# A change to a kernel

A Trainium2 kernel in Tile. Each change is traced through the code before it is run; then its result is given, and at the end why.

## The inputs

From the reference program:

~~~python
D_MODEL = 1024
BATCH = 1
SEQ = 1024
DEPTH = 1
DEC_BATCH = 8
DEC_SEQ = 8
PAST_LEN = 8192
PAGE_SIZE = 128
D_MIX = D_MODEL
RWKV_DIM = D_MIX // 2
RWKV_HEAD = 64
RWKV_HEADS = RWKV_DIM // RWKV_HEAD
LRU_DIM = D_MIX // 4
LRU_BLOCKS = 4
LRU_BLOCK = LRU_DIM // LRU_BLOCKS
CONV_W = 4
LRU_C = 8.0
S5_DIM = D_MIX - RWKV_DIM - LRU_DIM
S5_GROUP = 16
S5_GROUPS = S5_DIM // S5_GROUP
S5_STATE = 64
D_IN = 3 * RWKV_DIM + 2 * LRU_DIM + S5_DIM
LORA_DECAY = 64
LORA_A = 64
LORA_MV = 32
LORA_GATE = 160
N_MEM = 256
MEM_HEADS = 4
MEM_HEAD_DIM = D_MODEL // MEM_HEADS
D_FF = -(-8 * D_MODEL // (3 * 256)) * 256
RMS_EPS = 1e-6
GN_EPS = 64e-5
kernel_name = 'hybrid_rwkv7_rglru_s5_decoder'
~~~

The reference program's inputs, by name, type and shape:

~~~text
x_prompt: float32 [1, 1024, 1024]
x_sample: float32 [8, 8, 1024]
mem_prompt: float32 [1, 256, 1024]
state_shift: float32 [1, 8, 1024]
state_wkv: float32 [1, 8, 8, 64, 64]
state_conv: float32 [1, 8, 3, 256]
state_lru: float32 [1, 8, 256]
state_s5_re: float32 [1, 8, 16, 64]
state_s5_im: float32 [1, 8, 16, 64]
cache_mem_k: float32 [1, 8, 256, 4, 256]
cache_mem_v: float32 [1, 8, 256, 4, 256]
norm_mix: float32 [1, 1024]
w_in: float32 [1, 1024, 2304]
w_out: float32 [1, 1024, 1024]
mu_rkv: float32 [1, 1536]
mu_wag: float32 [1, 3, 1024]
mu_v: float32 [0, 1024]
w0: float32 [1, 512]
w1: float32 [1, 1024, 64]
w2: float32 [1, 64, 512]
a0: float32 [1, 512]
a1: float32 [1, 1024, 64]
a2: float32 [1, 64, 512]
v0: float32 [0, 512]
v1: float32 [0, 1024, 32]
v2: float32 [0, 32, 512]
g1: float32 [1, 1024, 160]
g2: float32 [1, 160, 512]
k_k: float32 [1, 512]
k_a: float32 [1, 512]
r_k: float32 [1, 8, 64]
ln_x_w: float32 [1, 512]
ln_x_b: float32 [1, 512]
conv_w: float32 [1, 4, 256]
conv_b: float32 [1, 256]
lru_wa: float32 [1, 4, 64, 64]
lru_ba: float32 [1, 256]
lru_wi: float32 [1, 4, 64, 64]
lru_bi: float32 [1, 256]
lru_lambda: float32 [1, 256]
s5_a_re: float32 [1, 16, 64]
s5_a_im: float32 [1, 16, 64]
s5_log_dt: float32 [1, 16]
s5_b_re: float32 [1, 16, 64, 16]
s5_b_im: float32 [1, 16, 64, 16]
s5_c_re: float32 [1, 16, 16, 64]
s5_c_im: float32 [1, 16, 16, 64]
s5_d: float32 [1, 256]
s5_w_glu: float32 [1, 256, 512]
s5_b_glu: float32 [1, 512]
norm_mem_q: float32 [1, 1024]
norm_mem_kv: float32 [1, 1024]
mem_wq: float32 [1, 1024, 1024]
mem_wk: float32 [1, 1024, 1024]
mem_wv: float32 [1, 1024, 1024]
mem_wo: float32 [1, 1024, 1024]
norm_ffn: float32 [1, 1024]
ffn_w_up: float32 [1, 1024, 5632]
ffn_w_down: float32 [1, 2816, 1024]
norm_final: float32 [1024]
~~~

## The kernel

This version passes the check below. Parts that the changes do not touch are left out, as marked.

~~~python
import math
from contextlib import ExitStack, contextmanager
import concourse.bass as bass
import concourse.tile as tile
from concourse import mybir
F32 = mybir.dt.float32
F32R = mybir.dt.float32r
AF = mybir.ActivationFunctionType
OP = mybir.AluOpType
AX = mybir.AxisListType
NOSYNC = mybir.DependencyInfo(mybir.DependencyClass.NoSync, mybir.DependencyReason.DATA)
P = 128
T = 1088
W = (576, 512)
OFF = (0, 576)
GX = ([(0, 288), (288, 288)], [(0, 512)])
GH = ([(0, 288), (288, 296)], [(0, 256), (256, 256)])
NFF = 22
DECAY = math.exp(-0.5)
CW = 137
VEC = {}
def _vec_layout():
    names = [('norm_mix', 8), ('norm_mem_q', 8), ('norm_mem_kv', 8), ('norm_ffn', 8), ('norm_final', 8),
             ('mu_rkv', 12), ('mu_wag', 24), ('w0', 4), ('a0', 4), ('k_k', 4), ('k_a', 4), ('r_k', 4),
             ('ln_x_w', 4), ('ln_x_b', 4), ('conv_w', 8), ('conv_b', 2), ('lru_ba', 2), ('lru_bi', 2),
             ('lru_lambda', 2), ('s5_b_glu', 4), ('state_lru', 16), ('state_conv', 48)]
    o = 0
    for n, w in names:
        VEC[n] = (o, w)
        o += w
    return o
NV = _vec_layout()
CST = {}
def _cst_layout():
    o = 0
    for n, w in [('ident', 128), ('ones', 128), ('blk', 128), ('mask', 128), ('maskS', 128), ('rmask', 8),
                 ('ident64', 64), ('ident16', 16), ('scan', 576)]:
        CST[n] = (o, w)
        o += w
    return o
NC_ = _cst_layout()
def body(tc, I, O, dbg=None):
    nc = tc.nc
    V, S, G, TE = nc.vector, nc.scalar, nc.gpsimd, nc.tensor
    es = ExitStack()
    DRAM = bass.MemoryType.DRAM
    PSUM = bass.MemoryType.PSUM
    R, L_ = "right", "left"
    def pool(name, stack, side=None, space=None, bufs=1):
        kw = dict(name=name, bufs=bufs)
        if space is not None:
            kw['space'] = space
        if space != DRAM:
            kw['reuse_waits'] = "tile"
        if side is not None:
            kw['side'] = side
        return stack.enter_context(tc.tile_pool(**kw))
    def act(out, in_, f=AF.Copy, **kw):
        return S.activation(out, in_, f, **kw)
    def stt(out, a, s, b, o0, o1):
        return V.scalar_tensor_tensor(out, a, s, b, op0=o0, op1=o1)
    def tt(out, a, b, op, eng=None):
        return (eng or V).tensor_tensor(out, a, b, op=op)
    def ts(out, a, s1, s2=None, o0=OP.mult, o1=None, eng=None):
        if s2 is None:
            return (eng or V).tensor_scalar(out, a, s1, None, op0=o0)
        return (eng or V).tensor_scalar(out, a, s1, s2, op0=o0, op1=o1)
    def f32(ap):
        return ap.bitcast(F32)
    def bc(ap, shape):
        return ap.to_broadcast(shape)
    def sview(ap):
        return ap.rearrange("p (b t) -> p b t", t=9)[:, :, 1:9]
    def bview(ap):
        return ap.rearrange("p (b t) -> p b t", t=8)
# ... lines 76 to 78 left out
    wp = pool("wp", es, bufs=2)
    CT = []
    def load_c(pl, first, last):
        lo, hi = CST[first][0], sum(CST[last])
        t = pl.tile([P, hi - lo], F32, name="C_" + first)
        ld(t, I['cst'][:, lo:hi])
        CT.append((t, lo, hi))
    def c_(n, a=0, b=None):
        o, w = CST[n]
        for t, lo, hi in CT:
            if lo <= o < hi:
                return t[:, o - lo + a:o - lo + (w if b is None else b)]
    def v_(n, i=None, k=1):
        o, w = VEC[n]
        if i is None:
            return vec[:, o:o + w]
        return vec[:, o + i:o + i + k]
    load_c(cst, 'ident', 'ones')
    vec = cst.tile([P, NV], F32, name="vec")
    ld(vec, I['vec'])
    ident, ones = c_('ident'), c_('ones')
    kc = cst.tile([P, 8], F32, name="kc")
# ... lines 101 to 103 left out
    def load_w(ap, shape=(P, 8, P)):
        raw = wp.tile(list(shape), F32, name="wr", tag="wr")
        ld(raw, ap)
        return wsplit(raw, list(shape))
    def wsplit(raw, shape):
        hi = wp.tile(shape, F32R, name="wh", tag="wh")
        lo = wp.tile(shape, F32R, name="wl", tag="wl")
        act(hi, raw)
        tt(lo, raw, f32(hi), OP.subtract, G)
        return hi, lo
    pace = [[], 0, 1]
    def paced(mi):
        if pace[0]:
            if pace[1] == 0:
                tc.add_manual_dep(mi.ins, pace[0].pop(0).ins.name, NOSYNC, reason="pace")
                pace[1] = pace[2]
            pace[1] -= 1
    @contextmanager
    def behind(marks, head, step):
        pace[:] = [list(marks), head, step]
        yield
        pace[:] = [[], 0, 1]
    def mm3(out, w, x, n, first=True, last=True, **kw):
        for k in range(n):
            (wh, wl), (xh, xl) = w(k), x(k)
            paced(TE.matmul(out, wh, xh, start=first and k == 0, stop=False, **kw))
            paced(TE.matmul(out, wh, xl, start=False, stop=False, **kw))
            paced(TE.matmul(out, wl, xh, start=False, stop=last and k == n - 1, **kw))
    def rsq(out, in_, scale, eps):
        act(out, in_, AF.Ln, scale=scale, bias=eps)
        act(out, out, AF.Exp, scale=-0.5)
    def split(hi, lo, src):
        act(hi, src)
        tt(lo, src, f32(hi), OP.subtract)
    yr = [[dram.tile([P, 2, W[hf]], F32, name=f"yr{hf}{gr}") for gr in range(2)] for hf in range(2)]
    yb = [[dram.tile([P, W[hf]], F32, name=f"yb{hf}{m}") for m in range(2)] for hf in range(2)]
    yc_d = [[dram.tile([P, W[hf]], F32, name=f"yc{hf}{m}") for m in range(2)] for hf in range(2)]
    kscr = dram.tile([8, P, 256], F32, name="kscr")
    vscr = dram.tile([2, P, 1024], F32, name="vscr")
    wag_d = [[[dram.tile([P, W[hf]], F32, name=f"wag{hf}{kd}{p}") for p in range(4)] for kd in range(2)] for hf in range(2)]
    g_d = [dram.tile([P, 4, W[hf]], F32, name=f"g{hf}") for hf in range(2)]
    NCH = (9, 8)
    ar_d = [dram.tile([P, 4, NCH[hf], 2, 64], F32, name=f"ar{hf}") for hf in range(2)]
    bk_d = [dram.tile([P, 4, NCH[hf], 2, 64], F32, name=f"bk{hf}") for hf in range(2)]
    v_d = [dram.tile([P, 4, W[hf]], F32, name=f"v{hf}") for hf in range(2)]
    bv_d = [dram.tile([P, 4, W[hf]], F32, name=f"bv{hf}") for hf in range(2)]
# ... lines 150 to 153 left out
    H, RS = [], []
    for hf, hp in ((0, hpA), (1, hpB)):
        w = W[hf] + (8 if hf == 0 else 0) + 1
        H.append((hp.tile([P, 8, w], F32R, name="HH"), hp.tile([P, 8, w], F32R, name="HL")))
        RS.append(hp.tile([P, w], F32, name="RS"))
# ... lines 159 to 164 left out
    def bst():
        return psB.tile([P, 512], F32, name="bs", tag="bs", bufs=1)
    def mmt():
        return psD.tile([P, 512], F32, name="mm", tag="mm", bufs=2)
    def smt():
        return psS.tile([P, 512], F32, name="s5", tag="s5", bufs=5)
    HA, LA = H[0]
    HB, LB = H[1]
    NG = (GH[0], [(0, 256), (256, 256)])
    for t in H[0]:
        act(t[:, :, 0:1], bc(k_zero[:, :, None], [P, 8, 1]))
    def load_x(hf, gi):
# ... lines 177 to 180 left out
        for k in range(0, 8, 4):
            x = mp.tile([P, 4, 296], F32, name="x", bufs=4)[:, :, :n]
# ... lines 183 to 195 left out
    drv = mc.tile([P, 64], F32, name="drv")
# ... lines 197 to 219 left out
    pcs = [mc.tile([P, 4, 16], F32, name="pcs0"), mc.tile([P, 4, 8], F32, name="pcs1")]
    pa = mc.tile([P, 2, 8, 8], F32, name="pa")
    pas = mc.tile([P, 2, 8, 8], F32, name="pas")
    zlast = mc.tile([P, 12], F32, name="zlast")
    xlast = mc.tile([P, 2, 3], F32, name="xlast")
    hlast = mc.tile([P, 2], F32, name="hlast")
    def hx(hf, c0, n, s=0):
        HH, HL = H[hf]
        c = slice(1 + c0 - s, 1 + c0 - s + n)
        return lambda k: (HH[:, k, c], HL[:, k, c])
    def win(hf, w, evac):
        wh, wl = w
        for c0, n in GH[hf]:
            pt = mmt()
            mm3(pt[:, :n], lambda k: (wh[:, k, :], wl[:, k, :]), hx(hf, c0, n), 8)
            evac(c0, n, min(n, 512 - c0), pt[:, :n], RS[hf][:, 1 + c0:1 + c0 + n])
    zw, za, zl, zgh, zgl, zq = (lp.tile([P, T], F32R, name=n) for n in ("zw", "za", "zl", "zgh", "zgl", "zq"))
    lo64, hi64 = slice(0, 64), slice(64, 128)
    act(zq[96:128], bc(k_zero[96:128], [32, T]))
    LW = []
    for i, (a, b, mus) in enumerate(((0, 128, (0, 1)), (128, 256, (2,)), (256, 288, (2,)))):
        w = b - a
        raw = wp.tile([P, 8, P], F32, name="wr", tag="wr")
        ld(raw[:, :, :w], I['lora1'][:, :, a:b])
        lmu = lp.tile([P, 8, P], F32, name="lmu", bufs=2) if i < 2 else raw[:, :, 32:64]
# ... lines 245 to 248 left out
        if i < 2:
            LW.append((raw, lmu))
        else:
            LW.append((raw,))
        if i == 0:
            load_x(0, 0)
    def split_w(i, k):
        src, w = LW[i][k], (64 if i == 2 else P)
        pl, tg = (lp, ("lh", "ll")) if (i, k) == (1, 0) else (wp, ("wh", "wl"))
        hi = pl.tile([P, 8, P], F32R, name="wh", tag=tg[0])
        lo = pl.tile([P, 8, P], F32R, name="wl", tag=tg[1])
        act(hi[:, :, :w], src[:, :, :w])
        tt(lo[:, :, :w], src[:, :, :w], f32(hi[:, :, :w]), OP.subtract, V if (i, k) == (0, 0) else G)
        return hi, lo
    def combine(i, w, hf, c0, n, p0, p1):
        r1 = slice(32, 64) if i == 2 else slice(0, w)
        t, u = (lp.tile([P, 512], F32, name=nm, bufs=nb) for nm, nb in (("lt", 2), ("lu", 1)))
# ... lines 266 to 270 left out
        if n > m:
            views.append((bview(u[:, m:m + 64]), sview(t[:, m:n])))
        for d, s in views:
            if i == 0:
# ... lines 275 to 294 left out
    def low_rank(i, ws, hf, gs):
        pts = [[smt() for _ in gs] for _ in range(2)]
        for s, (wh, wl) in enumerate(ws):
            for pt, (c0, n) in zip(pts[s], gs):
                mm3(pt[:, :n], lambda k: (wh[:, k, :], wl[:, k, :]), hx(hf, c0, n, s), 8)
        for p0, p1, (c0, n) in zip(*pts, gs):
            combine(i, P, hf, c0, n, p0[:, :n], p1[:, :n])
# ... lines 302 to 316 left out
    for hf in range(2):
        low_rank(1, ws1, hf, GH[hf])
    wh, wl = split_w(2, 0)
    for hf in range(2):
        for c0, n in NG[hf]:
            pt = smt()
            s = 2 if c0 else 1
            mm3(pt[:64, :n + 2], lambda k: (wh[:, k, :64], wl[:, k, :64]), hx(hf, c0, n + 2, s), 8)
            combine(2, 32, hf, c0, n, pt[:32, s:n + s], pt[32:64, s - 1:n + s - 1])
    sho = lp.tile([P, 8, 9], F32, name="sho")
# ... lines 327 to 334 left out
    p5 = sp.tile([P, 536], F32, name="p5")
    ld(p5, I['s5p'])
    are, aim, ldt = p5[:, 0:8], p5[:, 8:16], p5[:, 16:24]
    Bre, Bim, Cre, Cim = (p5[:, 24 + 128 * i:152 + 128 * i].rearrange("p (g q) -> p g q", g=8) for i in range(4))
    q5 = sp.tile([P, 96], F32, name="q5")
# ... lines 340 to 352 left out
    def cmul(ore, oim, xr, xi, yr, yi, t, neg=False):
        tt(ore, xr, yr, OP.mult)
        tt(t, xi, yi, OP.mult)
        tt(ore, ore, t, OP.subtract)
        tt(oim, xr, yi, OP.mult)
        tt(t, xi, yr, OP.mult)
        if neg:
            stt(oim, oim, -1.0, t, OP.mult, OP.subtract)
        else:
            tt(oim, oim, t, OP.add)
    pw = sp.tile([P, 2, 9, 8], F32, name="pw")
    tsm = sp.tile([P, 1152], F32, name="tsm")
    def powers(t, i1):
        for d in (1, 2, 4):
            lo, hi = i1, i1 + d
            n = [P, d, 8]
            cmul(t[:, 0, hi:hi + d], t[:, 1, hi:hi + d], t[:, 0, lo:lo + d], t[:, 1, lo:lo + d],
                 bc(t[:, 0, hi - 1:hi], n), bc(t[:, 1, hi - 1:hi], n),
                 tsm[:, :8 * d].rearrange("p (a b) -> p a b", b=8))
# ... lines 372 to 393 left out
    bb = sp.tile([P, 2, 8, 16], F32, name="bb")
# ... lines 395 to 397 left out
    def pwb(ri, n0, n1):
        return bc(pw[:, ri, n0:n1, :].rearrange("p t g -> p g t")[:, :, :, None], [P, 8, n1 - n0, 16])
    wt5 = sp.tile([P, 8, 2, 8, 16], F32, name="wt5", tag="wt5")
# ... lines 401 to 404 left out
    cq = sk.tile([P, 2, 8, 9, 16], F32, name="cq", tag="cq")
# ... lines 406 to 409 left out
    wend = sk.tile([P, 8, 2, P], F32, name="wend", tag="wend")
# ... lines 411 to 416 left out
    ks = sp.tile([16, 16, P], F32, name="ks", tag="wt5")
    dd = sp.tile([16, 16], F32, name="dd")
# ... lines 419 to 434 left out
    ks_d = dram.tile([16, 16, P], F32, name="ks_d")
    ld(ks_d, ks)
    s5c.close()
    l3 = wp.tile([32, 512], F32, name="l3", tag="wr")
    ld(l3, I['lora3'])
    l3s = lp.tile([P, 512], F32R, name="l3s")
# ... lines 441 to 444 left out
    raw = wp.tile([P, 1024], F32, name="wr", tag="wr")
    ld(raw, I['lora2'])
    l2h = lp.tile([P, 1024], F32R, name="l2h")
    l2g, l2w, l2a = (lp.tile([P, 512], F32R, name=n) for n in ("l2g", "l2w", "l2a"))
# ... lines 449 to 453 left out
    for hf in range(2):
        for p in range(4):
            for kind in range(3):
                t = lp.tile([P, W[hf]], F32, name="wag", tag=("lmu", "wag")[(p + kind) % 2], bufs=2)
                for c0, n in GX[hf]:
# ... lines 459 to 466 left out
                    else:
                        m2 = slice(512 + P * p, 512 + P * p + P)
                        mm3(pt[:, :n], lambda k: (l2h[:, m2], l2g[:, m]), lambda k: (zgh[:, cols], zgl[:, cols]), 1, last=False)
                        TE.matmul(pt[:, :n], l3s[:, m], zq[:, cols], start=False, stop=True)
                        V.tensor_copy(t[:, c0:c0 + n], pt[:, :n])
                ld(wag_d[hf][kind][p] if kind < 2 else g_d[hf][:, p, :], t)
    u_d = dram.tile([2, P, 8, CW], F32, name="u_d")
    for m in range(2):
        w = load_w(I['w_in'][16 + m])
        uv = lp.tile([P, 8 * CW], F32, name="us", tag=("lh", "ll")[m]).rearrange("p (s c) -> p s c", s=8)
        G.memset(uv[:, :, 128:129], 0.0)
        for hf in range(2):
            def evac_u(c0, n, k, pt, rs):
                c = c0 // 8 + 64 * hf
                tt(uv[:, :, c:c + k // 8].rearrange("p s c -> p c s"), bview(pt[:, :k]), bview(rs[:, :k]), OP.mult)
                if n > k:
                    tt(uv[:, :, 129:137].rearrange("p s c -> p c s"), sview(pt[:, k:]), sview(rs[:, k:]), OP.mult)
# ... lines 484 to 487 left out
    EB = {'zb': 2, 'z': 2, 'k': 2, 't': 5}
    def e(name, tag="t"):
        return ep.tile([P, 592 if tag == 'zb' else 576], F32, name=name, tag=tag, bufs=EB[tag])
    sp = pool("s5", s5, R)
    toe = sp.tile([P, 16, P], F32, name="toe", tag="toe")
    G.memset(toe, 0.0)
    U = sp.tile([P, 16, CW], F32, name="U", tag="U")
# ... lines 495 to 498 left out
    XX = sp.tile([P, 2, 8, CW], F32, name="XX", tag="x")
    G.memset(XX[:, :, :, 0:1], 0.0)
    ld(XX[:, :, :, 129:137], I['s5x0'])
    wsm = sp.tile([P, 2, 8, 8], F32, name="wsm")
    tsm = sp.tile([P, 512], F32, name="tsm", tag="th", bufs=2)
# ... lines 504 to 513 left out
    XB = XX[:, :, :, 1:129].rearrange("p r g (k j) -> p r g k j", j=8)
    def cmac(dre, dim, xr, xi, yr, yi, t):
        for d, a, b, op in ((dre, xr, yr, OP.add), (dre, xi, yi, OP.subtract), (dim, xr, yi, OP.add), (dim, xi, yr, OP.add)):
            tt(t, a, b, OP.mult)
            tt(d, d, t, op)
    def swap(ap):
        st = ap.ap[1][0]
        return bass.AP(tensor=ap.tensor, offset=ap[:, 1:2].offset, ap=[ap.ap[0], [-st, 2]] + list(ap.ap[2:]))
    def cmac2(d, x, j, t):
        shape = list(d.shape)
        ex = (lambda ap: ap[:, :, :, None]) if len(shape) == 4 else (lambda ap: ap)
        yr, yi = bc(ex(pa[:, 0:1, j]), shape), bc(ex(pas[:, :, j]), shape)
        tt(t, x, yr, OP.mult)
        tt(d, d, t, OP.add)
        tt(t, swap(x), yi, OP.mult)
        tt(d, d, t, OP.add)
# ... lines 530 to 536 left out
    for g in (slice(0, 4), slice(4, 8)):
        tv = sp.tile([P, 512], F32, name="tsm", tag="th", bufs=2)[:, :420].rearrange("p (g k j) -> p g k j", k=15, j=7)
# ... lines 539 to 541 left out
    s5o = sp.tile([P, 2, 8, 9], F32, name="s5o")
# ... lines 543 to 546 left out
    ys = sp.tile([P, 16, CW], F32, name="ys", tag="y")
# ... lines 548 to 561 left out
    y_d = dram.tile([P, 16, CW], F32, name="y_d")
    ld(y_d, ys)
    gw = sk.tile([P, 2, 512], F32, name="gw", tag="wend")
    ld(gw, I['w_glu'])
    gwh = sp.tile([P, 2, 512], F32R, name="gwh", tag="toe")
    gwl = sk.tile([P, 2, 512], F32R, name="gwl", tag="cq")
    act(gwh, gw)
    tt(gwl, gw, f32(gwh), OP.subtract, G)
    yc = sp.tile([P, 2, 8, CW], F32, name="yc", tag="x")
    gh = sp.tile([P, 2, T], F32R, name="gh", tag="U")
    gl = sp.tile([P, 2, T], F32R, name="gl", tag="y")
# ... lines 573 to 578 left out
    for hf in range(2):
        for m in range(2):
            yo = sp.tile([P, W[hf]], F32, name="yo", tag="yo", bufs=2)
            for c0, n in GX[hf]:
                c = slice(OFF[hf] + c0, OFF[hf] + c0 + n)
                pts = []
                for half in (1, 0):
                    pt = smt()
                    o = 256 * half + P * m
                    mm3(pt[:, :n], lambda k: (gwh[:, k, o:o + P], gwl[:, k, o:o + P]),
                        lambda k: (gh[:, k, c], gl[:, k, c]), 2)
                    pts.append(pt)
                th = sp.tile([P, 512], F32, name="th", bufs=2)
                act(th[:, :n], pts[0][:, :n], AF.Tanh, scale=0.5, bias=bgh[:, 2 + m:3 + m])
# ... lines 593 to 597 left out
    OWN = (slice(0, 64), slice(64, 128))
# ... lines 599 to 605 left out
        def ev(c0, n, m, pt, rs):
            tt(zb[:, 1 + c0:1 + c0 + n], pt, rs, OP.mult)
# ... lines 608 to 617 left out
    def blocksum(hf, src, use):
        for c0, n in GX[hf]:
            pt = bst()
            TE.matmul(pt[:, :n], blk, src[:, c0:c0 + n], start=True, stop=True)
            use(slice(c0, c0 + n), pt[:, :n])
    inv_d = [dram.tile([4, 4, 8, 32, 32], F32, name=f"inv_d{hf}") for hf in range(2)]
    inv_e = [dram.tile([4, 4, 8, 32, 32], F32, name=f"inv_e{hf}") for hf in range(2)]
    sd_d = dram.tile([4, P, 8], F32, name="sd_d")
    sd_e = dram.tile([4, P, 8], F32, name="sd_e")
    off_d = [dram.tile([2, 32, 4, 8, 32], F32, name=f"off_d{hf}") for hf in range(2)]
    def rwkv_operands(hf, gr):
        w = W[hf]
        wide = ep.tile([P, 2, 576], F32, name="nr2", bufs=1)
        nr2 = wide[:, :, :w]
        ks_ = []
        for i in range(2):
            p = 2 * gr + i
            k = zmix(hf, 4 + p, "k")
            ks_.append(k)
            rn = e("rn")[:, :w]
            act(rn, k, AF.Square, scale=v_('k_k', p))
            blocksum(hf, rn, lambda c, pt: ts(nr2[:, i, c], pt, 1e-24, o0=OP.max))
        act(nr2, nr2, AF.Ln, scale=2.0 ** 30)
        act(nr2, nr2, AF.Exp, scale=-0.5, bias=k_ln30)
        for i in range(2):
# ... lines 643 to 652 left out
            L = Pt = f
# ... lines 654 to 659 left out
            if hf == 0:
                V.tensor_copy(pcs[0][:, p, 8:16], Pt[:, 519:576:8])
            cv = lambda ap: ap.rearrange("p (c t) -> p c t", t=64)
            stt(ta, ta, 0.5, Pi, OP.mult, OP.mult)
            tt(Pi, k, Pi, OP.mult)
# ... lines 665 to 676 left out
            xa = ep.tile([P, 8, 64], F32, name="xa", bufs=2)
# ... lines 678 to 682 left out
            if hf == 0:
# ... lines 684 to 687 left out
                xs = ep.tile([P, 64], F32, name="xs", bufs=1)
                tt(xs, pt[:, :64], c_('maskS', 0, 64), OP.mult)
                xd = ep.tile([P, 8], F32, name="xd", bufs=1)
# ... lines 691 to 697 left out
            ld(v_d[hf][:, p, :], v)
            blocksum(hf, r, lambda c, pt: tt(r[:, c], pt, v[:, c], OP.mult))
            ld(bv_d[hf][:, p, :], r)
    lruw = mc.tile([P, 2, 2, P], F32, name="lruw")
    ld(lruw, I['lru_w'])
    def lru(hf, m):
        w = W[hf]
        ext = e("ext", "zb")
        exs = ep.tile([P, 8, 11], F32, name="exs", bufs=1)
# ... lines 707 to 711 left out
        def evac_x(c0, n, k, pt, rs):
            tt(ext[:, 3 + c0:3 + c0 + k], pt[:, :k], rs[:, :k], OP.mult)
            if n > k:
                tt(exs[:, :, 3:11], sview(pt[:, k:]), sview(rs[:, k:]), OP.mult)
# ... lines 716 to 731 left out
        xc = xc[:, :w]
        tha, thi, a, t2, mu = (e(n)[:, :w] for n in ("tha", "thi", "a", "t2", "mult"))
        for c0, n in GX[hf]:
            for k, (t, b) in enumerate(((tha, bah), (thi, bih))):
# ... lines 736 to 739 left out
        act(a, tha, AF.Exp, scale=ns, bias=ns)
        act(t2, tha, AF.Tanh, scale=s, bias=s)
        tt(mu, a, a, OP.mult)
        stt(mu, mu, 1.0, t2, OP.add, OP.mult)
        act(mu, mu, AF.Sqrt, bias=k_tiny)
        if not hf:
# ... lines 746 to 748 left out
        t8 = ep.tile([P, 8], F32, name="t8", bufs=1)
# ... lines 750 to 761 left out
        else:
            V.tensor_copy(hlast[:, m:m + 1], hs[:, 511:512])
            ho = ep.tile([P, 8], F32, name="ho", bufs=1)
# ... lines 765 to 767 left out
        def evac_g(c0, n, k, pt, rs):
            tt(gz[:, c0:c0 + k], pt[:, :k], rs[:, :k], OP.mult)
            if n > k:
                tt(bview(gz[:, 512:576]), sview(pt[:, k:]), sview(rs[:, k:]), OP.mult)
# ... lines 772 to 788 left out
    def pct(n="pp"):
        return pc.tile([P, 512], F32, name=n, tag="pp", bufs=PPB)
    def unit_inverse(Xt, Wt, nu, nb):
        Xv = Xt[:nu, :nb * nb].rearrange("p (s t) -> p s t", t=nb)
        Wv = Wt[:nu, :nb * nb].rearrange("p (s t) -> p s t", t=nb)
        G.memset(Wt[:nu, :nb * nb], 0.0)
        G.memset(Wt[:nu, 0:nb * nb:nb + 1], 1.0)
        tm = ip.tile([P, 256], F32, name="tm")
        for j in range(nb - 1, 0, -1):
            n = [nu, j, nb - j]
            tv = tm[:nu, :j * (nb - j)].rearrange("p (s t) -> p s t", s=j)
            tt(tv, bc(Xv[:, 0:j, j:j + 1], n), bc(Wv[:, j:j + 1, j:nb], n), OP.mult)
            tt(Wv[:, 0:j, j:nb], Wv[:, 0:j, j:nb], tv, OP.add)
    def inverse(hf):
        Xu, Wu = (ip.tile([P, 1024], F32, name=n, tag=n) for n in ("Xu", "Wu"))
# ... lines 804 to 806 left out
        WT = iw.tile([P, 4, 8, 64], F32, name="WT", bufs=WTBUF)
        TZ, XO = (ip.tile([P, 4, 8, 32], F32, name=n, tag=t) for n, t in (("TZ", "Xu"), ("XO", "Wu")))
# ... lines 809 to 833 left out
    def sample_inverse():
        Xu, Wu = ip.tile([64, 64], F32, name="Xs"), ip.tile([64, 64], F32, name="Ws")
        ld(Xu, sd_d.rearrange("i (u s) t -> (i u) (s t)", s=8))
        unit_inverse(Xu, Wu, 64, 8)
        ld(sd_e.rearrange("i (u s) t -> (i u) (s t)", s=8), Wu)
        wd = ip.tile([P, 4, 8], F32, name="wd")
        ld(wd, sd_e.rearrange("i p t -> p i t"))
        WT = iw.tile([P, 4, 64], F32, name="WTS")
        for i in range(4):
            tt(WT[:, i].rearrange("p (b t) -> p b t", t=8), bc(wd[:, i, None, :], [P, 8, 8]),
               bc(c_('rmask')[:, :, None], [P, 8, 8]), OP.mult)
        return WT
    state = [None, None]
    RING = 4
    PPB, CHB, WTBUF = 2, 3, 1
    chs_es = ExitStack()
    class Chunks:
        def __init__(self, hf, side):
            self.hf = hf
            self.es = ExitStack()
            self.marks, self.ds = [], []
            if hf == 0:
                Chunks.p = pool("chunks", chs_es, side)
            else:
                self.es = chs_es
        def t(self, shape, name, bufs=1):
            return self.p.tile(shape, F32, name=name, bufs=bufs)
        def prep(self, c0, n):
# ... lines 862 to 872 left out
            for gr in range(2):
                g2 = slice(2 * gr, 2 * gr + 2)
                AR, BK, vt = ARs[:, g2], BKs[:, g2], vts[:, g2]
                XT = t([P, 2, n, 64], "XT", RING)
                SV = t([P, 2, 2, n, 64], "SV", RING)
# ... lines 878 to 881 left out
                for i in range(2):
                    for j in range(n):
                        for h in range(2):
# ... lines 885 to 887 left out
                            if before:
                                tc.add_manual_dep(mi.ins, before.ins.name, NOSYNC, reason="in turn")
# ... lines 890 to 913 left out
                for h in range(2):
                    x = OWN[1 - h]
                    for j in range(n):
                        act(SV[x, :, h, j, :], pv[64 * j:64 * j + 64, :, 64 * h:64 * h + 64])
                out.append(dict(AR=AR, XT=XT, SV=SV, BKt=BKt))
            return out
        def start(self, ds):
            self.carry = [None, None]
            for gr in range(2):
                SV = ds[gr]['SV']
# ... lines 924 to 934 left out
        def chain(self, u, ds, nx, WT):
# ... lines 936 to 938 left out
            for j in range(2):
# ... lines 940 to 942 left out
                def mark(mi):
                    self.marks.append(mi)
                for gr in range(2):
                    AR, SV = ds[gr]['AR'], ds[gr]['SV']
                    ch = self.ctile()
                    chs.append(ch)
                    for i in range(2):
                        for h in range(2):
# ... lines 951 to 954 left out
                    V.tensor_copy(u0, ch[:, 0])
                    u0s.append(u0)
                for gr in range(2):
                    ch, u0, SV, AR = chs[gr], u0s[gr], ds[gr]['SV'], ds[gr]['AR']
# ... lines 959 to 969 left out
                for gr in range(2):
# ... lines 971 to 986 left out
                    else:
                        so = mc.tile([P, 2, 64], F32, name="S", bufs=4)
# ... lines 989 to 1001 left out
        def ctile(self):
            return pc.tile([P, 4, 2, 64], F32, name="ch", tag="ch", bufs=CHB)
        def ytile(self):
            return self.t([P, 2, 2, 256], "Y")
# ... lines 1006 to 1035 left out
        def sample_chain(self, ds, WT):
# ... lines 1037 to 1039 left out
            CH = []
            for gr in range(2):
                AR, SV = ds[gr]['AR'], ds[gr]['SV']
# ... lines 1043 to 1045 left out
                ch = self.ctile()
                CH.append(ch)
                for i in range(2):
                    for h in range(2):
# ... lines 1050 to 1097 left out
        def begin(self):
            self.ds = [self.prep(2 * u, 2) for u in range(2)]
        def run(self, WT):
            if not self.ds:
                self.begin()
            ds = self.ds
            self.start(ds[0])
            for u in range(4):
                self.chain(u, ds[u], ds[u + 1] if u < 3 else None, WT)
                if u < 2:
                    ds.append(self.prep(2 * u + 4, 2))
        def run_sample(self, WS):
            self.sample_chain(self.prep(8, 1), WS)
    X, A_, XP = [None, None], [None, None], [None, None]
    x_d = [dram.tile([P, 8, W[hf]], F32, name=f"x{hf}") for hf in range(2)]
    post = ExitStack()
    def open_post(hf):
        xp = pool(f"x{hf}", post, R)
        XP[hf] = xp
        X[hf] = xp.tile([P, 8, W[hf]], F32, name="X")
        A_[hf] = pool(f"acts{hf}", post, R)
        for k in range(0, 8, 2):
            ld(X[hf][:, k:k + 2], I['xr'][:, k:k + 2, OFF[hf]:OFF[hf] + W[hf]])
    def ax(hf, name):
        return A_[hf].tile([P, W[hf]], F32R, name=name, tag="a", bufs=16)
    def split_a(hf, src, name):
        hi, lo = ax(hf, name + "h"), ax(hf, name + "l")
        split(hi, lo, src)
        return hi, lo
    def load_a(hf, src, name):
        t = twp.tile([P, 576], F32, name="raw", tag="raw", bufs=RAW)[:, :W[hf]]
        ld(t, src)
        return split_a(hf, t, name)
    def tmp(name):
        return twp.tile([P, 576], F32, name=name, tag="t", bufs=2)
    def acc_tile(i):
        return (twp, twl)[i % 2].tile([P, 576], F32, name="acc", tag="acc")
    class Norm:
        def __init__(self, hf):
            self.hf = hf
            self.pieces = GX[hf]
            self.acc = acc_tile(hf)
        def add(self, kt, c0, n):
            src, acc = X[self.hf][:, kt, c0:c0 + n], self.acc[:, c0:c0 + n]
            if kt == 0:
                act(acc, src, AF.Square)
            else:
                sq = tmp("sq")
                act(sq[:, :n], src, AF.Square)
                tt(acc, acc, sq[:, :n], OP.add)
        def factor(self):
            for c0, n in self.pieces:
                pt = mm_[0]()
                a = self.acc[:, c0:c0 + n]
                TE.matmul(pt[:, :n], ones, a, start=True, stop=True)
                act(a, pt[:, :n], AF.Ln, scale=1.0 / 1024.0, bias=k_rms)
            lo, hi = self.pieces[0][0], sum(self.pieces[-1])
            rs = self.acc[:, lo:hi]
            act(rs, rs, AF.Exp, scale=-0.5)
            return lo, hi, rs
        def finish(self, gname, put):
            lo, hi, rs = self.factor()
            for kt in range(8):
                h = tmp("h")[:, :hi - lo]
                stt(h, X[self.hf][:, kt, lo:hi], v_(gname, kt), rs, OP.mult, OP.mult)
                put(kt, h)
    def project(w, src, hf, evac, behind=None):
        for mt in range(8):
            wh, wl = load_w(w[mt])
            for c0, n in GX[hf]:
                pt = mm_[0]()
                mm3(pt[:, :n], lambda k: (wh[:, k, :], wl[:, k, :]),
                    lambda k: (src[k][0][:, c0:c0 + n], src[k][1][:, c0:c0 + n]), 8)
                if behind:
                    behind()
                    behind = None
                evac(mt, c0, n, pt[:, :n])
    def residual(hf, norm):
        def ev(mt, c0, n, pt):
            x = X[hf][:, mt, c0:c0 + n]
            tt(x, x, pt, OP.add)
            norm.add(mt, c0, n)
        return ev
    def normed(norm, gname, name):
        out = []
        norm.finish(gname, lambda kt, h: out.append(split_a(norm.hf, h, name)))
        return out
    def w_out(hf):
        Y = []
        srcs = [yr[hf][k // 2][:, k % 2, :] for k in range(4)] + [yb[hf][m] for m in range(2)] + [yc_d[hf][m] for m in range(2)]
        for s in srcs:
            Y.append(load_a(hf, s, "y"))
        nm = Norm(hf)
        project(I['w_out'], Y, hf, residual(hf, nm))
        return nm
    def queries(hf, nm):
        Q, hq = [], []
        for kt in range(8):
            hi, lo = ax(hf, "hqh"), ax(hf, "hql")
            act(hi, X[hf][:, kt], AF.Copy, scale=v_('norm_mem_q', kt))
            stt(lo, X[hf][:, kt], v_('norm_mem_q', kt), f32(hi), OP.mult, OP.subtract)
            hq.append((hi, lo))
        def ev(mt, c0, n, pt):
            if c0 == 0:
                Q.append(qp_.tile([P, 576], F32, name="q", tag="q", bufs=8))
            tt(Q[mt][:, c0:c0 + n], pt, nm.acc[:, c0:c0 + n], OP.mult)
        project(I['wq'], hq, hf, ev, nm.factor)
        return Q
    def softmax(pt, tag="", bufs=3):
        m = tp.tile([P, 4], F32, name="st", tag="st" + tag, bufs=4)
        V.tensor_reduce(m[:, 0:1], pt, axis=AX.X, op=OP.max, negate=True)
        ts(m[:, 1:2], m[:, 0:1], 1.0 / 16.0)
        pr = tp.tile([P, 256], F32, name="pr", tag="pr" + tag, bufs=bufs)
        act(pr, pt, AF.Exp, scale=1.0 / 16.0, bias=m[:, 1:2], accum_out=m[:, 2:3])
        V.reciprocal(m[:, 3:4], m[:, 2:3])
        ts(pr, pr, m[:, 3:4])
        return pr
    def sct():
        return ps2.tile([P, 512], F32, name="sc", tag="sc", bufs=2)
    def sst():
        return ps2.tile([P, 512], F32, name="ss", tag="ss", bufs=1)
    def raw_t(name):
        return twp.tile([P, 576], F32, name=name, tag="raw", bufs=RAW)
    RAW = 6
    def pTt():
        return ps2.tile([P, 512], F32, name="pT", tag="pT", bufs=2)
    OA = [None, None]
    def attend(hf, Q):
        OA[hf] = [(ax(hf, "oh"), ax(hf, "ol")) for _ in range(8)]
        for h in range(4):
            kr = tp.tile([P, 2, 256], F32, name="kr", tag="kr")
            ld(kr, kscr[2 * h:2 * h + 2].rearrange("k p m -> p k m"))
            kh, kl, vh, vl = (tp.tile([P, 2, 256], F32R, name=nm) for nm in ("kh", "kl", "vh", "vl"))
            split(kh, kl, kr)
            vr = tp.tile([P, 2, 256], F32, name="vr", tag="kr")
            ld(vr, vscr[:, :, 256 * h:256 * h + 256].rearrange("k p m -> p k m"))
            split(vh, vl, vr)
            for t0 in (0, 256):
                qh = tp.tile([P, 2, 256], F32R, name="qh")
                ql = tp.tile([P, 2, 256], F32R, name="ql")
# ... lines 1238 to 1240 left out
                for s in range(2):
                    sc = sct()
                    tok = slice(P * s, P * s + P)
                    mm3(sc[:, :256], lambda k: (qh[:, k, tok], ql[:, k, tok]), lambda k: (kh[:, k, :], kl[:, k, :]), 2)
                    pr = softmax(sc[:, :256])
                    for mt in range(2):
                        TE.transpose(pT[:, 256 * mt + P * s:256 * mt + P * s + P], pr[:, P * mt:P * mt + P], ident)
                ph = tp.tile([P, 2, 256], F32R, name="ph")
                pl = tp.tile([P, 2, 256], F32R, name="pl")
                split(ph, pl, pT.rearrange("p (m t) -> p m t", m=2))
                po = ps2.tile([P, 2, 256], F32, name="po", tag="po", bufs=1)
                for dt in range(2):
                    dc = slice(P * dt, P * dt + P)
                    mm3(po[:, dt], lambda k: (vh[:, k, dc], vl[:, k, dc]), lambda k: (ph[:, k, :], pl[:, k, :]), 2)
                for dt in range(2):
                    hi, lo = OA[hf][2 * h + dt]
                    split(hi[:, t0:t0 + 256], lo[:, t0:t0 + 256], po[:, dt])
    def attend_sample(Q):
        osb = tp.tile([P, 4, 2, 64], F32, name="osb")
        qsm = tp.tile([P, 8, 64], F32, name="qsm")
        for k in range(8):
            V.tensor_copy(qsm[:, k], Q[k][:, 512:576])
        for b in range(8):
            qp = tp.tile([P, 8, 32], F32, name="qp", bufs=1)
# ... lines 1265 to 1277 left out
            pts = tp.tile([P, 256], F32, name="pr", tag="prs", bufs=2)
# ... lines 1279 to 1286 left out
            ot = tp.tile([P, 256], F32, name="pr", tag="prs", bufs=2)
# ... lines 1288 to 1294 left out
        for k in range(8):
            hi, lo = OA[0][k]
            split(hi[:, 512:576], lo[:, 512:576], osb[:, k // 2, k % 2])
    late_norm = []
    def w_o(hf):
        nm = Norm(hf)
        put = residual(hf, nm)
        def ev(mt, c0, n, pt):
            put(mt, c0, n, pt)
            if c0 + n == W[hf]:
                ld(x_d[hf][:, mt], X[hf][:, mt])
        project(I['wo'], OA[hf], hf, ev, late_norm.pop(0) if late_norm else None)
        return nm
    def slot(hf, i, name):
        if i < 16:
            return ax(hf, name)
        return xs_.tile([P, W[hf]], F32R, name=name, tag=f"x{hf}", bufs=12)
    def blocks(hf, nm):
        rs = nm.factor()[2]
        w = W[hf]
        n = w // 2
        left = list(range(28))
        def pair():
            return [slot(hf, left.pop(0), nm_) for nm_ in ("bh", "bl")]
        M = {q: [None] * 4 for q in ("11", "21", "22", "t1", "t2", "t3", "t4")}
        for k in range(4):
            h1, h2 = (tmp("h")[:, :w] for _ in range(2))
            stt(h1, X[hf][:, k], v_('norm_ffn', k), rs, OP.mult, OP.mult)
            if k % 2 == 0:
                first = pair()
            c = slice(n * (k % 2), n * (k % 2) + n)
            M["11"][k] = [t[:, c] for t in first]
            split(*M["11"][k], h1[:, :n])
            stt(h2, X[hf][:, k + 4], v_('norm_ffn', k + 4), rs, OP.mult, OP.mult)
            ta, tb = (raw_t("bt")[:, :w] for _ in range(2))
            tt(ta[:, :n], h1[:, n:], h1[:, :n], OP.subtract)
            tt(ta[:, n:], h2[:, n:], ta[:, :n], OP.subtract)
            tt(tb[:, :n], h2[:, n:], h1[:, n:], OP.subtract)
            tt(tb[:, n:], h2[:, :n], ta[:, n:], OP.subtract)
            for src, names in ((h2, ("21", "22")), (ta, ("t1", "t2")), (tb, ("t3", "t4"))):
                h, l = pair()
                split(h, l, src)
                for i, q in enumerate(names):
                    M[q][k] = h[:, n * i:n * i + n], l[:, n * i:n * i + n]
        return M
    class Memory:
        def load(self):
            self.es = ExitStack()
            self.p = mp = pool("mem", self.es, R)
            self.h, self.l = [], []
            acc = mp.tile([P, 512], F32, name="macc")
            for i in range(4):
                x = mp.tile([P, 512], F32, name="mx", tag="t", bufs=2)
                xv = x.rearrange("p (k t) -> p k t", k=2)
                ld(xv, I['mem'][:, 2 * i:2 * i + 2])
                h, lo = (qp_.tile([P, 2, 256], F32R, name=nm, tag="q", bufs=8) for nm in ("mh", "ml"))
                for k in range(2):
                    gain = v_('norm_mem_kv', 2 * i + k)
                    act(h[:, k], xv[:, k], AF.Copy, scale=gain)
                    stt(lo[:, k], xv[:, k], gain, f32(h[:, k]), OP.mult, OP.subtract)
                if i == 0:
                    act(acc, x, AF.Square)
                else:
                    act(x, x, AF.Square)
                    tt(acc, acc, x, OP.add)
                self.h.append(h)
                self.l.append(lo)
            pt = mmt()
            for i in range(2):
                TE.matmul(pt[:, :256], ones, acc[:, 256 * i:256 * i + 256], start=i == 0, stop=i == 1)
            self.rs = rs = mp.tile([P, 260], F32, name="mrs")
            act(rs[:, :256], pt[:, :256], AF.Ln, scale=1.0 / 1024.0, bias=k_rms)
            pt = mmt()
            for m in range(2):
                for i in range(2):
                    o = 256 * i + P * m
                    TE.matmul(pt[:, m:m + 1], acc[:, o:o + P], ones[:, 0:1], start=i == 0, stop=i == 1)
            act(rs[:, 256:258], pt[:, 0:2], AF.Ln, scale=1.0 / 1024.0, bias=k_rms)
            act(rs[:, :258], rs[:, :258], AF.Exp, scale=-0.5)
        def keys(self, mts):
            mh, ml = self.h, self.l
            for mt in mts:
                wh, wl = load_w(I['wk'][mt])
                pt = mmt()
                mm3(pt[:, :256], lambda k: (wh[:, k, :], wl[:, k, :]),
                    lambda k: (mh[k // 2][:, k % 2, :], ml[k // 2][:, k % 2, :]), 8)
                t = self.p.tile([P, 512], F32, name="mt", tag="t", bufs=2)[:, :256]
                tt(t, pt[:, :256], self.rs[:, :256], OP.mult)
                ld(kscr[mt], t)
                ld(O['mem_kT'][mt], t)
        def values(self, half):
            mh, ml = self.h, self.l
            pts = [mmt() for _ in range(2)]
            for q in range(4):
                raw = wp.tile([P, 2, 512], F32, name="wr", tag="wr")
                ld(raw, I['wv'][2 * q:2 * q + 2, :, 512 * half:512 * half + 512].rearrange("k p c -> p k c"))
                vh, vl = wsplit(raw, [P, 2, 512])
                for m in range(2):
                    c = slice(m * P, (m + 1) * P)
                    mm3(pts[m], lambda k: (mh[q][:, k, c], ml[q][:, k, c]),
                        lambda k: (vh[:, k, :], vl[:, k, :]), 2, first=q == 0, last=q == 3)
            for m in range(2):
                t = self.p.tile([P, 512], F32, name="mt", tag="t", bufs=2)
# ... lines 1398 to 1400 left out
    M = Memory()
    def pr(d):
        return tc.high_priority(offset=d)
    mm_ = [mmt]
    C0 = Chunks(0, L_)
    WS = sample_inverse()
    C0.run_sample(WS)
    with pr(1500):
        WTA = inverse(0)
# ... lines 1410 to 1415 left out
    with pr(800):
        WTB = inverse(1)
# ... lines 1418 to 1439 left out
    with pr(800):
        QA = queries(0, nm)
# ... lines 1442 to 1444 left out
    at = ExitStack()
    ps2 = pool("ps2", at, space=PSUM)
    mm_[0] = lambda: ps2.tile([P, 512], F32, name="mm", tag="mm", bufs=2)
# ... lines 1448 to 1452 left out
    QB = queries(1, nm)
    with pr(4000):
        attend_sample(QA)
    nmA = w_o(0)
    with pr(4000):
        attend(1, QB)
# ... lines 1459 to 1463 left out
    ps3 = pool("ps3", ff, space=PSUM)
    def mm4():
        return ps3.tile([P, 512], F32, name="mm", tag="mm", bufs=8)
    mm_[0] = mm4
    MB = [None, None]
    def blocks_a():
        MB[0] = blocks(0, nmA)
    late_norm.append(blocks_a)
    with pr(300):
        nmB = w_o(1)
    g_h = [[dram.tile([P, W[hf]], F32, name=f"g{hf}_{f}") for f in range(NFF)] for hf in range(2)]
    ring = [None, None]
    turn = [0, 0, 0]
    def load_raw(ap):
        turn[0] += 1
        i = turn[0] % 6
        if i < 4:
            if ring[0] is None:
                ring[0] = XP[0].tile([P, 8, 576], F32, name="X").rearrange("p a b -> p (a b)")
            raw = ring[0][:, 1024 * i:1024 * i + 1024]
        else:
            raw = wp.tile([P, 8, P], F32, name="wr", tag="wr").rearrange("p a b -> p (a b)")
        ld(raw.rearrange("p (a b) -> p a b", a=8), ap)
        return raw.rearrange("p (a b) -> p a b", a=8)
    def wset(src):
        turn[1] += 1
        i = turn[1] % 8 if MB[1] else turn[1] % 4
        if i < 4:
            st = wp.tile([P, 8, P], F32R, name="st", tag=("wh", "wl")[i % 2])
        else:
            if ring[1] is None:
                ring[1] = XP[1].tile([P, 8, 512], F32R, name="X").rearrange("p a (b c) -> p (a b) c", c=P)
            st = ring[1][:, 8 * (i - 4):8 * (i - 4) + 8]
        hi, lo = st[:, 0:4], st[:, 4:8]
        act(hi, src)
        tt(lo, src, f32(hi), OP.subtract, G)
        return hi, lo
    def up(f, parts):
        g, u = load_raw(I['w_up'][f]), load_raw(I['w_up'][NFF + f])
        a11, a12, a21, a22 = g[:, 0:4], g[:, 4:8], u[:, 0:4], u[:, 4:8]
        N = [w // 2 for w in W]
        A, B, C, Y, P5 = {}, {}, {}, {}, {}
        p5 = raw_t("p5")
        for hf in parts:
            Y[hf] = raw_t("gy")[:, :W[hf]]
            P5[hf] = p5[:, 288 * hf:288 * hf + N[hf]]
        def product(banks, w, q, first, use):
            hi, lo = wset(w)
            for hf in parts:
                n = N[hf]
                if first:
                    banks[hf] = mm4()[:, :n]
                mm3(banks[hf], lambda k: (hi[:, k, :], lo[:, k, :]), lambda k: MB[hf][q][k], 4, first=first,
                    skip_group_check=True)
                use(hf, banks[hf], Y[hf][:, :n], Y[hf][:, n:], P5[hf])
        def sums(x, y, op):
            t = tmp("st")[:, :512].rearrange("p (k m) -> p k m", k=4)
            tt(t, x, y, op)
            return t
        def u1(hf, bank, y1, y2, p5):
            act(y1, bank)
        def u2(hf, bank, y1, y2, p5):
            tt(y1, y1, bank, OP.add)
            act(y1, y1, AF.Silu)
        def u3(hf, bank, y1, y2, p5):
            act(p5, bank)
        def u4(hf, bank, y1, y2, p5):
            act(y2, bank)
        def u5(hf, bank, y1, y2, p5):
            tt(y2, y2, bank, OP.add)
            act(y2, y2, AF.Silu)
        def u6(hf, bank, y1, y2, p5):
            tt(p5, p5, bank, OP.add)
            tt(y2, y2, p5, OP.mult)
        def u7(hf, bank, y1, y2, p5):
            tt(y1, y1, bank, OP.mult)
            ld(g_h[hf][f], Y[hf])
        product(A, a11, "11", True, u1)
        product(B, a12, "21", True, u2)
        s1 = sums(a21, a22, OP.add)
        product(C, s1, "t1", True, u3)
        s2 = sums(s1, a11, OP.subtract)
        product(A, s2, "t2", False, u4)
        product(C, sums(a12, s2, OP.subtract), "22", False, u5)
        product(A, sums(a11, a21, OP.subtract), "t3", False, u6)
        product(A, a22, "t4", False, u7)
    AHEAD = 2
    for f in range(AHEAD):
        up(f, [0])
    MB[1] = blocks(1, nmB)
    for f in range(AHEAD):
        up(f, [1])
    for f in range(AHEAD, NFF):
        up(f, [0, 1])
    for hf in range(2):
        X[hf] = XP[hf].tile([P, 8, W[hf]], F32, name="X")
    def chunk(fs):
        ws, gs = [], ([], [])
        for f in fs:
            raw = wp.tile([P, 1024], F32, name="wr", tag="wr")
            ld(raw, I['w_down'][f])
            halves = []
            for i in range(2):
                h, l = (xs_.tile([P, 512], F32R, name=nm_, tag=f"x{(i + f) % 2}", bufs=12) for nm_ in ("dh", "dl"))
                act(h, raw[:, 512 * i:512 * i + 512])
                tt(l, raw[:, 512 * i:512 * i + 512], f32(h), OP.subtract, G)
                halves.append((h, l))
            ws.append(halves)
            for hf in range(2):
                t = raw_t("gr")[:, :W[hf]]
                ld(t, g_h[hf][f])
                gs[hf].append(split_a(hf, t, "g"))
        return ws, gs
    def down(ch, hf, c0, n, mts=range(8), after=None):
        ws, gs = ch
        for mt in mts:
            pt = mm4()
            m = slice(P * (mt % 4), P * (mt % 4) + P)
            mm3(pt[:, :n], lambda k: [t[:, m] for t in ws[k][mt // 4]],
                lambda k: [t[:, c0:c0 + n] for t in gs[hf][k]], len(ws))
            x = X[hf][:, mt, c0:c0 + n]
            tt(x, x, pt[:, :n], OP.add)
            if after:
                after(mt)
    def inverse_rms(n, parts, rs):
        pt = mm4()
        for i, a in enumerate(parts):
            TE.matmul(pt[:, :n], ones, a, start=i == 0, stop=i == len(parts) - 1)
        rsq(rs, pt[:, :n], 1.0 / 1024.0, k_rms)
    def normalise(late, mts, eng=None):
        hf, c0, n, _, acc = late
        for mt in mts:
            x = X[hf][:, mt, c0:c0 + n]
            tt(x, x, acc, OP.mult, eng)
            if mt % 2:
                ld(O['y'][:, mt - 1:mt + 1, OFF[hf] + c0:OFF[hf] + c0 + n], X[hf][:, mt - 1:mt + 1, c0:c0 + n])
    ch = chunk(range(2))
    for mt in range(8):
        for hf in range(2):
            ld(X[hf][:, mt], x_d[hf][:, mt])
    for mt in range(8):
        for hf in range(2):
# ... lines 1606 to 1609 left out
        for hf in range(2):
# ... lines 1611 to 1614 left out
    for gi, (hf, c0, n) in enumerate([(0, 0, 288), (0, 288, 288), (1, 0, 256), (1, 256, 256)]):
        acc = acc_tile(gi)[:, :n]
        sqs = []
        def square(mt):
# ... lines 1619 to 1621 left out
            else:
                sqs.append(tmp("sq")[:, :n])
                act(sqs[-1], x, AF.Square)
            if mt > 1:
# ... lines 1626 to 1631 left out
        down(ch, hf, c0, n, after=square)
# ... lines 1633 to 1640 left out
OUTS = {'y': (P, 8, T), 'shift': (P, 8, 9), 'wkv_p': (4, P, 64), 'wkv_s': (P, 4, 8, 64), 'conv': (2, P, 9, 3),
        'lru': (2, P, 9), 's5': (P, 2, 8, 9), 'mem_kT': (8, P, 256), 'mem_v': (2, P, 1024)}
def prepare(inputs):
    import numpy as np
    D = {k: np.asarray(v) for k, v in inputs.items()}
    f = np.float32
    def cm(a):
        return np.ascontiguousarray(a.T.reshape(8, P, -1).transpose(1, 0, 2))
    def wt(w):
        kk, m = w.shape
        return np.ascontiguousarray(w.reshape(kk // P, P, m // P, P).transpose(2, 1, 0, 3))
    A = {}
# ... lines 1653 to 1675 left out
    def put(name, a):
        o, w = VEC[name]
        vec[:, o:o + w] = a
# ... lines 1679 to 1689 left out
    def putc(name, a):
        o, w = CST[name]
        cst[:, o:o + w] = a
# ... lines 1693 to 1698 left out
    same = s // 8 == t // 8
# ... lines 1700 to 1708 left out
    def gn(a):
        return a.reshape((8, 2, 64) + a.shape[2:]).transpose((1, 2, 0) + tuple(range(3, a.ndim + 1))).reshape(
            (P, 8) + a.shape[2:])
    ldt = np.broadcast_to(D['s5_log_dt'][0][:, None], (16, 64))
    parts = [gn(D['s5_a_re'][0]), gn(D['s5_a_im'][0]), gn(ldt)]
    parts += [gn(D[n][0]).reshape(P, 128) for n in ('s5_b_re', 's5_b_im')]
    parts += [gn(D[n][0].transpose(0, 2, 1)).reshape(P, 128) for n in ('s5_c_re', 's5_c_im')]
    A['s5p'] = np.ascontiguousarray(np.concatenate(parts, 1))
    A['s5d'] = np.ascontiguousarray(D['s5_d'][0].reshape(16, 16).T)
    A['s5x0'] = np.ascontiguousarray(np.stack(
# ... lines 1719 to 1739 left out
def kernel(**inputs):
    import concourse.bacc as bacc
    from concourse.bass_utils import run_bass_kernel_spmd
    A = prepare(inputs)
    nc = bacc.Bacc("TRN2", target_bir_lowering=False, num_devices=1)
    I = {k: nc.dram_tensor("in_" + k, v.shape, mybir.dt.from_np(v.dtype), kind="ExternalInput").ap()
         for k, v in A.items()}
    O = {k: nc.dram_tensor("out_" + k, s, F32, kind="ExternalOutput").ap() for k, s in OUTS.items()}
    with tile.TileContext(nc, schedule_with_timeline_sim=True) as tc:
        body(tc, I, O)
    r = run_bass_kernel_spmd(nc, [{"in_" + k: v for k, v in A.items()}], core_ids=[0]).results[0]
    return collect({k: r["out_" + k] for k in OUTS})
~~~

## The check

Each version is built for the chip and then run in the instruction-level simulator with its race detector on. The run must end, and the outputs must be finite and agree with the reference within bounds. A version can fail by a data race, a semaphore race, a deadlock, NaN or inf, wrong values, a read of memory that it has not written, or a refusal by the build. The simulator fills memory that was never written with NaN and refuses most reads of bytes that still belong to an earlier tile. Tile gives a tile its slot at its first write; tiles of one tag take their slots in the order in which the code first writes them, while other ready work may be reordered; a deadlock over slots is found when the kernel is built. The race detector takes semaphore waits and drains, with what follows from them, as order. Queue order serves between TensorE's matmuls and transposes, except in the row-tile case below; on another engine it does not order a compute instruction's write after an earlier compute instruction's read, whatever the distance. It also counts as data races, when nothing orders them, two engines on one PSUM bank and 32-partition quadrant, reads included; two matmuls from different row tiles of one tiling mode into one bank and quadrant; and two Pool instructions in which different Q7 cores both read or both write the same 16 partitions, the cores being counted from each operand's start partition. A wait on an engine's compute instruction covers its earlier compute instructions. Most reads of SBUF or PSUM bytes last written under another tensor's name are refused, padding included.

## Change 1, to the kernel above

~~~diff
--- before.py
+++ after.py
@@ -1316,8 +1316,9 @@
         left = list(range(28))
         def pair():
             return [slot(hf, left.pop(0), nm_) for nm_ in ("bh", "bl")]
-        M = {q: [None] * 4 for q in ("11", "21", "22", "t1", "t2", "t3", "t4")}
+        M = MB[hf] = {q: [None] * 4 for q in ("11", "21", "22", "t1", "t2", "t3", "t4")}
         for k in range(4):
+            yield
             h1, h2 = (tmp("h")[:, :w] for _ in range(2))
             stt(h1, X[hf][:, k], v_('norm_ffn', k), rs, OP.mult, OP.mult)
             if k % 2 == 0:
@@ -1336,7 +1337,6 @@
                 split(h, l, src)
                 for i, q in enumerate(names):
                     M[q][k] = h[:, n * i:n * i + n], l[:, n * i:n * i + n]
-        return M
     class Memory:
         def load(self):
             self.es = ExitStack()
@@ -1466,14 +1466,13 @@
         return ps3.tile([P, 512], F32, name="mm", tag="mm", bufs=8)
     mm_[0] = mm4
     MB = [None, None]
-    def blocks_a():
-        MB[0] = blocks(0, nmA)
-    late_norm.append(blocks_a)
+    late_norm.append(lambda: list(blocks(0, nmA)))
     with pr(300):
         nmB = w_o(1)
     g_h = [[dram.tile([P, W[hf]], F32, name=f"g{hf}_{f}") for f in range(NFF)] for hf in range(2)]
     ring = [None, None]
     turn = [0, 0, 0]
+    room = []
     def load_raw(ap):
         turn[0] += 1
         i = turn[0] % 6
@@ -1487,7 +1486,7 @@
         return raw.rearrange("p (a b) -> p a b", a=8)
     def wset(src):
         turn[1] += 1
-        i = turn[1] % 8 if MB[1] else turn[1] % 4
+        i = turn[1] % (8 if room else 4)
         if i < 4:
             st = wp.tile([P, 8, P], F32R, name="st", tag=("wh", "wl")[i % 2])
         else:
@@ -1498,7 +1497,7 @@
         act(hi, src)
         tt(lo, src, f32(hi), OP.subtract, G)
         return hi, lo
-    def up(f, parts):
+    def up(f, parts, between=iter(())):
         g, u = load_raw(I['w_up'][f]), load_raw(I['w_up'][NFF + f])
         a11, a12, a21, a22 = g[:, 0:4], g[:, 4:8], u[:, 0:4], u[:, 4:8]
         N = [w // 2 for w in W]
@@ -1539,18 +1538,22 @@
             tt(y1, y1, bank, OP.mult)
             ld(g_h[hf][f], Y[hf])
         product(A, a11, "11", True, u1)
+        next(between, None)
         product(B, a12, "21", True, u2)
         s1 = sums(a21, a22, OP.add)
         product(C, s1, "t1", True, u3)
         s2 = sums(s1, a11, OP.subtract)
         product(A, s2, "t2", False, u4)
+        next(between, None)
         product(C, sums(a12, s2, OP.subtract), "22", False, u5)
         product(A, sums(a11, a21, OP.subtract), "t3", False, u6)
         product(A, a22, "t4", False, u7)
-    AHEAD = 2
+        next(between, None)
+    AHEAD = 4
+    second = blocks(1, nmB)
     for f in range(AHEAD):
-        up(f, [0])
-    MB[1] = blocks(1, nmB)
+        up(f, [0], second)
+    room.append(True)
     for f in range(AHEAD):
         up(f, [1])
     for f in range(AHEAD, NFF):
~~~

### Trace

1. The diff, hunk by hunk.
 - `blocks` becomes a generator. `M = MB[hf] = {...}` is assigned inside it, with a `yield` at the head of each `k` trip, and the `return M` goes. It touches the tags "t" (through `tmp`), "raw" (`raw_t`), "a" and "x{hf}", and reads `X[hf]`.
 - `blocks_a` becomes `lambda: list(blocks(0, nmA))`.
 - A list `room` is added. `wset` now tests `room` instead of `MB[1]` before it uses `ring[1]` (the `X` slot of `XP[1]`).
 - `up` gains `between`, with three `next(between, None)` calls: after the "11" product, after the "t2" product, and at the end.
 - `AHEAD` goes from 2 to 4. `second = blocks(1, nmB)` is passed to the `[0]` calls, and `room.append(True)` follows that loop.

2. Generator for half 0. `project` calls `behind()` once, after its first matmul group. `list(...)` runs `nm.factor()`, sets `MB[0]`, and runs all four trips. Is `MB` bound by then? `MB = [None, None]` stands before `late_norm.append`, and `nmB = w_o(1)` comes after, so it is. `nmA` is bound as well.

3. Generator for half 1, counted by hand. It has four yields, so five `next` calls exhaust it.
 - f=0, call 1 (after "11"): `factor`, the dictionary, stop at the yield of k=0.
 - f=0, call 2 (after "t2"): body of k=0, stop at k=1.
 - f=0, call 3 (end): body of k=1.
 - f=1, call 4 (after "11"): body of k=2.
 - f=1, call 5 (after "t2"): body of k=3, end.
 - f=1 call 6, and f=2 and f=3: already exhausted, `None` is returned.
 So `MB[1]` is full before `up(f, [1])` reads it. The default `iter(())` is one shared empty iterator, which yields nothing. This place closes.

4. `ring[1]` takes the slot of `X[1]`. Could `wset` take it while `blocks(1)` still reads `X[1]`? `MB[1]` is now set at call 1, when `X[1]` is still needed, but the test is on `room`, which is appended after all four `[0]` calls. By step 3 the last read of `X[1]` is traced at f=1. `ring[1]` is first written at f=0 of the `[1]` loop or later, so the order is right.

5. PSUM. `mm4` has tag "mm" with 8 slots. Inside `up(f, [0])` the banks A, B and C are open. Call 1 adds `factor`, which takes one tile for each of the two pieces of half 1. At call 1 only A has been written, so three of the eight slots are held. The `ones` matmuls go to their own tiles, hence to banks other than A's, so the flags of A's accumulation group are not cleared between "11" and "t2". This closes.

6. Tag "raw", `RAW = 6`. In first-write order for f=0: gy (`u1`), p5 (`u3`), then ta and tb of k=0 (call 2), then ta and tb of k=1 (call 3). For f=1: gy, ta and tb of k=2, p5, ta and tb of k=3. At most gy, p5, ta and tb need to be live together, which is four of six. Every earlier holder's last use comes before the write that would need its slot. No cycle arises here.

7. Tags "a" and "x1". A trip pair takes two slots: k even takes four pairs and k odd three, so 8 + 6 + 8 + 6 = 28 tiles, which matches `range(28)`: 16 of tag "a" and 12 of "x1". The 16 "a" tiles replace `OA[1]`, whose readers are the matmuls of `w_o(1)`, traced earlier. This closes.

8. Tag "t", `bufs=2`, from `twp.tile([P, 576], F32, name=name, tag="t", bufs=2)`. Its users here are `h1` and `h2` in `blocks`, and `sums`, whose tile is `tmp("st")[:, :512]`. Is any `sums` tile live at a `next`?
 - Call 1: no `sums` tile of this `up` has been written. Call 1 itself writes no `tmp` tile, since `factor` works on `acc`. At f=1, call 4 writes h1 and h2 while no sum of f=1 exists, and the sums of f=0 have had all their reads traced. This closes.
 - Call 3: the last sums, for "22" and "t3", are already consumed by `wset`. This closes.
 - Call 2: `s2 = sums(s1, a11, OP.subtract)` is written before it and read by `wset` for `product(A, s2, "t2", ...)`. After the call comes `sums(a12, s2, OP.subtract)`, which reads `s2` again. So `s2` is live across call 2.

9. Call 2 of f=0 with slots. s1 takes slot 0 and s2 takes slot 1 (say). s1's readers are `wset(s1)` and the write of s2, all traced before, so slot 0 frees. Body of k=0: `stt(h1, X[hf][:, 0], ...)` takes slot 0. Next in the tag is `stt(h2, X[hf][:, 4], ...)`, which needs another slot.
 - Can h1 give back its slot first? h1 is read by `tt(ta[:, :n], h1[:, n:], h1[:, :n], ...)` and `tt(tb[:, :n], h2[:, n:], h1[:, n:], ...)`. The latter reads h2 as well, so h1 is held until h2 is written.
 - Can s2 give back its slot? Its remaining reader is `tt(t, x, y, op)` for `a12 - s2`. That instruction is itself the first write of a new tile of tag "t", traced after h2.

10. Could reordering escape this? Other ready work may move, but first writes within one tag keep the code's order: h1, h2, then the `a12 - s2` tile. Even if that order were relaxed, the `a12 - s2` tile would need a third slot while s2 and h1 hold both. So h2 waits for s2's release, s2's release waits for the `a12 - s2` write, and that write waits behind h2. The three tiles s2, h1 and h2 must coexist in two slots.

11. Was this present before? With `blocks(1, nmB)` between whole `up` calls, no sum was pending at h1 and h2, and inside `up` only two sums are needed at once: s1 with s2, then s2 with `a12 - s2`. The cycle is new. Call 5 at f=1 repeats it for k=3.

12. Remaining places. `AHEAD = 4` only changes the order of calls; `load_raw` still rotates over the same slots, and A, B and C of each call are released by `u7`, `u2` and `u5`. No wait that the code relied on is removed. The finding rests on the code and the slot rule stated with the check.

13. Weighing. The indices, the generator counts, PSUM, "raw" and `ring[1]` hold. The slot cycle on tag "t" at the second `next` of the first `up` is certain on any schedule and is met when the kernel is built, before any value is computed. The forecast is a deadlock over slots, found by the build.

Verdict before the run: it deadlocks (chance of passing: 4 in 100).

### Result

The version deadlocked.

~~~text
DeadlockException: Deadlock detected!
Tile X_17337 (needed by I-17383, InstDMACopy from kernel.py::1606) is waiting for a slot of tag 'X' (without tag= or offset=, a tile's tag is its name) of pool 'x0' (bufs=1); all of that tag's slots are held by X_12104.
Tile wr_12736 (needed by I-12737, InstDMACopy from kernel.py::1485) is waiting for a slot of tag 'wr' (without tag= or offset=, a tile's tag is its name) of pool 'wp' (bufs=2); all of that tag's slots are held by wr_12291, wr_12472.
Tile h_12186 (needed by I-12192, InstTensorScalarPtr from kernel.py::61) is waiting for a slot of tag 't' of pool 'tw' (bufs=2); all of that tag's slots are held by h_12185, st_12167.
If the tiles on a line above must be live at the same time, raise bufs= for their tag or give some of them another tag.
  line 1751, in kernel: with tile.TileContext(nc, schedule_with_timeline_sim=True) as tc:
~~~

## Trying a fix

Steps 8 to 10 found this: `st_12167` is `s2`, `h_12185` is `h1`, `h_12186` is `h2`, in pool `tw`, tag 't', two slots. The `wr_12736` and `X_17337` lines look like followers. The pause has to fall where no sum is live, as after "22".

~~~diff
--- before.py
+++ after.py
@@ -1545,6 +1545,6 @@
         s2 = sums(s1, a11, OP.subtract)
         product(A, s2, "t2", False, u4)
+        product(C, sums(a12, s2, OP.subtract), "22", False, u5)
         next(between, None)
-        product(C, sums(a12, s2, OP.subtract), "22", False, u5)
         product(A, sums(a11, a21, OP.subtract), "t3", False, u6)
         product(A, a22, "t4", False, u7)
~~~

After "22", `s2` and the difference `a12 - s2` have had all their reads traced, and the "t3" sum is not yet written, so `h1` and `h2` find both slots. Five `next` calls still exhaust the generator within f=1. Tag "raw" holds gy, p5, ta and tb, four of six. The remaining risk is a second fault hidden by this one, such as a slot wait over `ring[0]` or "wr"; it looks small, as those rotations are unchanged. Chance of passing: 88 in 100.

The patched version passed the check.

The patched version passed, which confirms that the pause after "22" builds without a slot deadlock and that no second fault shows in the check; it was not run on a chip. The patch cures the fault and adds no manual dependency; it sets the first writes of `h1` and `h2` behind that of the `a12 - s2` tile. It gives up only the chance of placing that `blocks` trip ahead of the "22" product. By the same count of tag "t", the pause could instead stand after `product(B, a12, "21", True, u2)`, before any sum of that call is written; that was not run. The try's "has to fall where no sum is live" is stricter than the rule: a live sum blocks the trip only if its remaining reader cannot run before `h2` is written.

## Why change 1 failed

The deciding rule is stated with the check: Tile gives a tile its slot at its first write, and tiles of one tag are first written in the order of the code. In the starting kernel `MB[1] = blocks(1, nmB)` stood between whole `up` calls. The reads of every sum of the earlier `up` calls were therefore traced before the first `h1`, and no trip of `blocks` could fall between a sum and its last reader.

On a chip. The build stops while the instructions are being ordered, so no program exists and nothing reaches a chip.

The trace in hindsight. The forecast was right, by the right cause. Steps 8 and 9 decided it, and they hold.

Step 5 is false: "one tile for each of the two pieces of half 1". `GX[1]` is `[(0, 512)]`, one piece, so with A two of eight slots are held, not "three of the eight".

Step 10 overreaches: "Even if that order were relaxed". The `a12 - s2` tile written ahead of `h1` could take `s1`'s slot and release `s2`. The cycle therefore rests on the order rule.

Step 12 is false where it says that `AHEAD = 4` "only changes the order of calls": the first `AHEAD` values of `f` go through `up` twice, so the calls of `up` rise from 24 to 26.

None of these errors bears on the finding. The pass of the patched version settles the slot question at both f=0 and f=1 for the new pause. Whether the old pause would also have stalled at f=1, for k=3, was not tested alone.

To carry over. When a generator's body is interleaved into a routine that draws on the same tag, count at each resume point the tiles whose remaining reader must wait for the body's first writes, as a reader that is itself a later first write of the tag must, plus those the body holds together, and compare with `bufs`. A pending reader that can run ahead of the body does not close the cycle. Here 1 + 2 exceeded 2.
